# A change to a kernel

A Trainium2 kernel in Tile. Each change is traced through the code before it is run; then its result is given, and at the end why.

## The inputs

From the reference program:

~~~python
D_MODEL = 2048
BATCH = 1
SEQ = 1024
DEPTH = 1
N_MIXERS = 3
EXPAND = 2
D_INNER = EXPAND * D_MODEL
CHUNK = 128
A_GROUPS = 8
A_GROUP_DIM = D_INNER // A_GROUPS
B_GROUPS = 8
B_GROUP_DIM = D_INNER // B_GROUPS
POOL_WINDOWS = (2, 4, 8, 16)
C_GROUPS = len(POOL_WINDOWS)
C_GROUP_DIM = D_INNER // C_GROUPS
EPS = 1e-6
kernel_name = "hybrid_gmlp_fnet_pool_encoder"
_drawn_inputs = setup_inputs
def setup_inputs(seed: int = 0) -> dict:
    key = jax.random.key(seed)
    ks = jax.random.split(key, 20)
    na, nb, nc = _layers_of_kind(0), _layers_of_kind(1), _layers_of_kind(2)
    f32 = jnp.float32
    nrm = lambda k, shape, s: jax.random.normal(k, shape, f32) * s
    din = D_MODEL ** -0.5
    dout = D_INNER ** -0.5
    return {
        "x": jax.random.normal(ks[0], (BATCH, SEQ, D_MODEL), f32),
        "a_norm": 1.0 + nrm(ks[1], (na, D_MODEL), 0.05),
        "a_w_in": nrm(ks[2], (na, D_MODEL, 3 * D_INNER), din),
        "a_v_gain": 1.0 + nrm(ks[3], (na, D_INNER), 0.05),
        "a_w_s": nrm(ks[4], (na, A_GROUPS, CHUNK, CHUNK), 0.5 * CHUNK ** -0.5),
        "a_b_s": 1.0 + nrm(ks[5], (na, A_GROUPS, CHUNK), 0.1),
        "a_w_out": nrm(ks[6], (na, D_INNER, D_MODEL), dout),
        "b_norm": 1.0 + nrm(ks[7], (nb, D_MODEL), 0.05),
        "b_w_in": nrm(ks[8], (nb, D_MODEL, 2 * D_INNER), din),
        "b_w_mix": nrm(ks[9], (nb, B_GROUPS, B_GROUP_DIM, B_GROUP_DIM), B_GROUP_DIM ** -0.5),
        "b_w_out": nrm(ks[10], (nb, D_INNER, D_MODEL), dout),
        "c_norm": 1.0 + nrm(ks[11], (nc, D_MODEL), 0.05),
        "c_w_in": nrm(ks[12], (nc, D_MODEL, 2 * D_INNER), din),
        "c_w_mix": nrm(ks[13], (nc, C_GROUPS, C_GROUP_DIM, C_GROUP_DIM), C_GROUP_DIM ** -0.5),
        "c_scale": 1.0 + nrm(ks[14], (nc, D_INNER), 0.1),
        "c_w_out": nrm(ks[15], (nc, D_INNER, D_MODEL), dout),
        "final_norm": 1.0 + nrm(ks[16], (D_MODEL,), 0.05),
    }
def setup_inputs(seed=0):
    import zlib
    import numpy as np
    out = dict(_drawn_inputs(seed))
    spreads = {}
    factors = {'a_v_gain': 6.355}
    for name, (base, spread) in spreads.items():
        noise = np.random.default_rng([zlib.crc32(name.encode()), seed]).standard_normal(out[name].shape)
        drawn = base * np.exp(spread * noise) if base else spread * noise
        out[name] = __import__('jax').numpy.asarray(drawn.astype(out[name].dtype))
    for name, factor in factors.items():
        out[name] = (out[name] * factor).astype(out[name].dtype)
    return out
~~~

## The kernel

This version passes the check below.

~~~python
from contextlib import ExitStack
import concourse.bass as bass
import concourse.tile as tile
from concourse import mybir
from concourse._compat import with_exitstack
F32 = mybir.dt.float32
F32R = mybir.dt.float32r
AF = mybir.ActivationFunctionType
ALU = mybir.AluOpType
PSUM = bass.MemoryType.PSUM
DRAM = bass.MemoryType.DRAM
P = 128
EPS = 1e-6
A_OF = {1: (11, 1, 22), 2: (21, 1, 22), 3: (11,), 4: (22,), 5: (11, 1, 12), 6: (21, -1, 11), 7: (12, -1, 22)}
B_OF = {1: (11, 1, 22), 2: (11,), 3: (12, -1, 22), 4: (21, -1, 11), 5: (22,), 6: (11, 1, 12), 7: (21, 1, 22)}
IN_ORDER = (1, 2, 5, 4, 3, 7, 6)
OUT_ORDER = (3, 5, 2, 4, 1, 7, 6)
TO_C = {1: ((11, 1), (22, 1)), 2: ((21, 1), (22, -1)), 3: ((12, 1), (22, 1)), 4: ((11, 1), (21, 1)),
        5: ((12, 1), (11, -1)), 6: ((22, 1),), 7: ((11, 1),)}
DONE_AFTER = {3: (), 5: (12,), 2: (), 4: (21,), 1: (), 7: (11,), 6: (22,)}
@with_exitstack
def gmlp_kernel(ctx, tc, x, xT, g_in, w_in, gain, wsT, bsT, w_out, fnorm, out):
    nc = tc.nc
    S, D = x.shape
    E = w_out.shape[0]
    NCH = S // P
    HCH = NCH // 2
    HT = S // 2
    G = wsT.shape[0]
    C = E // G
    CB = C // P
    JI = D // P // 4
    JO = E // P // 4
    NV = G // 2
    AHEAD, LOADS = 2, 3
    main = ctx.enter_context(tc.tile_pool(name="main", bufs=1))
    ps = ctx.enter_context(tc.tile_pool(name="ps", bufs=1, space=PSUM))
    dram = ctx.enter_context(tc.tile_pool(name="dram", bufs=1, space=DRAM))
    SLOTS = {"big": 25, "hl": 6, "sum": 3, "ax": 16}
    def slot(tag, name, dt=F32):
        return main.tile([P, 2, C], dt, tag=tag, name=name, bufs=SLOTS[tag])
    def bank_set(n, name):
        return [ps.tile([P, 2, 512], F32, tag=f"set{n}_{t}", name=f"{name}_{t}") for t in range(2)]
    def const(shape, name):
        return main.tile(shape, F32, tag=name, name=name)
    g_sb = const([P, D // P], "g_sb")
    nc.gpsimd.dma_start(out=g_sb, in_=g_in)
    bs_sb = const([P, G], "bs_sb")
    nc.gpsimd.dma_start(out=bs_sb, in_=bsT)
    mhalf = const([P, NCH], "mhalf")
    nc.gpsimd.memset(mhalf, -0.5)
    ws_sb = const([P, G, P], "ws_sb")
    nc.gpsimd.dma_start(out=ws_sb, in_=wsT.rearrange("g q p -> q g p"))
    rv = const([P, NCH], "rv")
    ssv = const([P, NCH, G], "ssv")
    ssv_t = const([P, NCH], "ssv_t")
    def inv_rms(ss, width, r):
        m = main.tile([P, ss.shape[1]], F32, tag="m_inv", name="m_inv", bufs=2)
        nc.vector.tensor_scalar(out=m, in0=ss, scalar1=1.0 / width, scalar2=EPS, op0=ALU.mult, op1=ALU.add)
        nc.gpsimd.tensor_tensor(out=r, in0=m, in1=mhalf[:, : ss.shape[1]], op=ALU.pow)
    def split(raw, hi, lo):
        nc.scalar.activation(out=hi, in_=raw, func=AF.Copy)
        nc.vector.tensor_tensor(out=lo, in0=raw, in1=hi.bitcast(F32), op=ALU.subtract)
    def mm3(acc, ah, al, bh, bl, start, stop, on=False):
        nc.tensor.matmul(out=acc, lhsT=ah, rhs=bh, start=start, stop=False, skip_group_check=on)
        nc.tensor.matmul(out=acc, lhsT=ah, rhs=bl, start=False, stop=False, skip_group_check=on)
        nc.tensor.matmul(out=acc, lhsT=al, rhs=bh, start=False, stop=stop, skip_group_check=on)
    def combine(of, load, tag, name):
        if len(of) == 1:
            return load(of[0])
        a, b = load(of[0]), load(of[2])
        s = slot("sum", name)
        nc.vector.tensor_tensor(out=s, in0=a, in1=b, op=ALU.add if of[1] > 0 else ALU.subtract)
        return s
    strips = [((E + 2 * i * C), (E + (2 * i + 1) * C)) for i in range(NV)]
    strips += [(g * C, 2 * E + g * C) for g in range(G)]
    outs = [(0, C), (2 * C, 3 * C)]
    steps = [("in", s, p, j) for s in range(len(strips)) for p in IN_ORDER for j in range(JI)]
    n_in = len(steps)
    steps += [("out", s, p, j) for p in OUT_ORDER for s in range(len(outs)) for j in range(JO)]
    v_dram = [[dram.tile([P, HCH, C], F32, tag=f"v{g}_{h}", name=f"v{g}_{h}") for h in range(2)] for g in range(G)]
    y_dram = [[dram.tile([P, CB, HT], F32, tag=f"y{g}_{h}", name=f"y{g}_{h}") for h in range(2)] for g in range(G)]
    a_dram = {(p, j): [dram.tile([P, 2, HT], F32, tag=f"a{p}_{j}{l}", name=f"a{p}_{j}{l}") for l in "hl"]
              for p in IN_ORDER for j in range(JI)}
    wraw, yraw, wparts, aparts = {}, {}, {}, {}
    hx = {}
    def load_w(step, block):
        kind, s, p, j = step
        mat, cols, n = (w_in, strips, JI) if kind == "in" else (w_out, outs, JO)
        cached = kind == "in" and s > 0
        key = (kind, s, 0 if cached else p, block, j)
        if key not in wraw:
            k = ((block // 10 - 1) * n + j) * 2 * P
            col = cols[s][block % 10 - 1]
            wraw[key] = slot("big", "w_raw")
            nc.sync.dma_start(
                out=wraw[key], in_=mat[k:k + 2 * P, col:col + C].rearrange("(u p) c -> p u c", p=P))
        return wraw[key]
    def load_y(step, block):
        _, _, p, j = step
        key = (p, block, j)
        if key not in yraw:
            g, b = divmod(((block % 10 - 1) * JO + j) * 2, CB)
            yraw[key] = slot("big", "y_raw")
            nc.gpsimd.dma_start(out=yraw[key], in_=y_dram[g][block // 10 - 1][:, b:b + 2, :])
        return yraw[key]
    def prefetch(i):
        if i >= len(steps):
            return
        kind, s, p, j = step = steps[i]
        for block in B_OF[p][::2]:
            load_w(step, block)
        if kind == "in" and s > 0:
            parts = [slot("big", f"a_{l}", F32R) for l in ("hi", "lo")]
            for t, d in zip(parts, a_dram[p, j]):
                nc.sync.dma_start(out=t.bitcast(F32), in_=d)
            aparts[i] = parts
        if kind == "out" and s == 0:
            for block in A_OF[p][::2]:
                load_y(step, block)
    normal = set()
    def h_block(step, block):
        key = ((block % 10 - 1) * JI + step[3], block // 10 - 1)
        t = hx[key]
        if key not in normal:
            normal.add(key)
            for u in range(2):
                k = key[0] * 2 + u
                nc.vector.scalar_tensor_tensor(
                    out=t[:, u], in0=t[:, u], scalar=g_sb[:, k:k + 1], in1=r_b[:, key[1]],
                    op0=ALU.mult, op1=ALU.mult)
        return t
    def feed(i):
        if i >= len(steps):
            return
        kind, s, p, j = step = steps[i]
        first = kind == "in" and s == 0
        if first or (kind == "out" and s == 0):
            load = h_block if first else load_y
            raw = combine(A_OF[p], lambda b: load(step, b), "sum", "a_sum")
            parts = [slot("ax", f"a_{l}", F32R) for l in ("hi", "lo")]
            split(raw, *parts)
            aparts[i] = parts
            if first:
                for t, d in zip(parts, a_dram[p, j]):
                    nc.gpsimd.dma_start(out=d, in_=t.bitcast(F32))
        elif kind == "out":
            aparts[i] = aparts[i - JO]
        raw = combine(B_OF[p], lambda b: load_w(step, b), "sum", "w_sum")
        wparts[i] = [slot("hl", f"w_{l}", F32R) for l in ("hi", "lo")]
        split(raw, *wparts[i])
    todo = []
    def work(n):
        for _ in range(min(n, len(todo))):
            todo.pop(0)()
    ones = slot("sum", "ones")
    nc.vector.memset(ones[:, 0, :P], 1.0)
    ss_x = bank_set(0, "ss_x")[0]
    order_x = [(jj, h) for j in range(JI) for jj in (j, JI + j) for h in range(2)]
    for n, (jj, h) in enumerate(order_x):
        t = hx[jj, h] = slot("big", "x_t")
        nc.sync.dma_start(
            out=t, in_=xT[jj * 2 * P:(jj + 1) * 2 * P, h * HT:(h + 1) * HT].rearrange("(u p) c -> p u c", p=P))
        sq = slot("ax", "sq_x")
        nc.scalar.activation(out=sq, in_=t, func=AF.Square)
        for u in range(2):
            nc.tensor.matmul(out=ss_x[:, h], lhsT=ones[:, 0, :P], rhs=sq[:, u], start=n < 2 and u == 0,
                             stop=n >= len(order_x) - 2 and u == 1)
    for i in range(LOADS):
        prefetch(i)
    m_x, r_b, t_x = slot("ax", "m_x"), slot("sum", "r_b"), slot("ax", "t_x")
    nc.vector.tensor_scalar(out=m_x, in0=ss_x, scalar1=1.0 / D, scalar2=EPS, op0=ALU.mult, op1=ALU.add)
    nc.scalar.activation(out=t_x, in_=m_x, func=AF.Sqrt)
    nc.vector.reciprocal(out=r_b, in_=t_x)
    nc.vector.tensor_tensor(out=t_x, in0=r_b, in1=r_b, op=ALU.mult)
    nc.vector.scalar_tensor_tensor(out=t_x, in0=t_x, scalar=-0.5, in1=m_x, op0=ALU.mult, op1=ALU.mult)
    nc.vector.scalar_tensor_tensor(out=r_b, in0=t_x, scalar=1.5, in1=r_b, op0=ALU.add, op1=ALU.mult)
    def finish_v(g, half, t, v, gains):
        sq = slot("ax", "sq_v")
        for c in range(2):
            n = half * HCH + 2 * t + c
            nc.scalar.activation(out=sq[:, c], in_=v[:, c], func=AF.Square, accum_out=ssv[:, n, g:g + 1])
            nc.vector.tensor_tensor(out=v[:, c], in0=v[:, c], in1=gains[:, g % 2], op=ALU.mult)
        nc.gpsimd.dma_start(out=v_dram[g][half][:, 2 * t:2 * t + 2], in_=v)
    def finish_rv():
        nc.vector.tensor_reduce(out=ssv_t, in_=ssv, axis=mybir.AxisListType.X, op=ALU.add)
        inv_rms(ssv_t, E, rv)
    Q = 32
    spatial = {}
    def prepare_spatial(g, c):
        vr = slot("ax", "v_raw")
        h, t = divmod(c, 2)
        nc.gpsimd.dma_start(out=vr, in_=v_dram[g][h][:, 2 * t:2 * t + 2])
        vp = [slot("ax", f"v_{l}", F32R) for l in ("hi", "lo")]
        split(vr, *vp)
        if c % 2 == 0:
            spatial["w"] = slot("ax", "ws_hl", F32R).rearrange("p a (l b) -> p a l b", l=4)
        ws = spatial["w"]
        for u in range(2):
            n = 2 * c + u
            at = 2 * (c % 2) + u
            wh, wl = ws[:, 0, at], ws[:, 1, at]
            nc.scalar.activation(out=wh, in_=ws_sb[:, g], func=AF.Copy, scale=rv[:, n:n + 1])
            nc.vector.scalar_tensor_tensor(
                out=wl, in0=ws_sb[:, g], scalar=rv[:, n:n + 1], in1=wh.bitcast(F32),
                op0=ALU.mult, op1=ALU.subtract)
            spatial[n] = wh, wl, vp[0][:, u], vp[1][:, u]
    def apply_spatial(g, n_set, prod):
        for half in range(2):
            banks = bank_set(n_set, f"sv{g}_{half}")
            for m in range(HCH):
                sv = banks[m // 2][:, m % 2]
                wh, wl, vh, vl = spatial[half * HCH + m]
                mm3(sv, wh, wl, vh, vl, True, True)
                y = prod[half][m // 2][:, m % 2]
                nc.vector.scalar_tensor_tensor(
                    out=y, in0=sv, scalar=bs_sb[:, g:g + 1], in1=y, op0=ALU.add, op1=ALU.mult)
            for t in range(2):
                todo.append(lambda half=half, t=t: finish_y(g, half, t, prod[half][t], 0))
                todo.append(lambda half=half, t=t: finish_y(g, half, t, prod[half][t], 1))
    yts = {}
    def finish_y(g, half, t, y, c):
        if c == 0:
            yts[0] = slot("ax", "y_t").rearrange("p a (b c) -> p (a b) c", c=2 * P)
        yt = yts[0]
        yv = y[:, c].rearrange("t (b q c) -> t b q c", b=CB, q=P // Q)
        for i in range(P // Q):
            for q in range(P // Q):
                nc.vector.transpose(
                    out=yt[q * Q:(q + 1) * Q, :, c * P + i * Q:c * P + (i + 1) * Q],
                    in_=yv[i * Q:(i + 1) * Q, :, q, :])
        if c == 1:
            nc.gpsimd.dma_start(out=y_dram[g][half][:, :, 2 * t * P:2 * (t + 1) * P], in_=yt)
    def products(i, banks, fresh):
        _, _, p, j = steps[i]
        (ah, al), (bh, bl) = aparts[i], wparts[i]
        last = j == (JI if i < n_in else JO) - 1
        for u in range(2):
            for m in range(HCH):
                t = slice(m * P, (m + 1) * P)
                mm3(banks[m // 2][:, m % 2], ah[:, u, t], al[:, u, t], bh[:, u], bl[:, u],
                    fresh and j == 0 and u == 0, last and u == 1, not fresh)
    def advance(i):
        prefetch(i + LOADS)
        feed(i + AHEAD)
    for i in range(AHEAD):
        feed(i)
    i = 0
    pending = None
    for s in range(len(strips)):
        is_v = s < NV
        g = s - NV
        a, b = s % 2, (s + 1) % 2
        sets, cs, gains = {}, {}, None
        if is_v:
            gains = slot("ax", "gain_b")
            nc.gpsimd.dma_start(
                out=gains.rearrange("p a b -> p (a b)"),
                in_=gain[:, 2 * s * C:2 * (s + 1) * C].broadcast_to([P, 2 * C]))
        def act(block, t, src, s=s, g=g, is_v=is_v, cs=cs, gains=gains):
            half, n = block // 10 - 1, block % 10 - 1
            d = cs[block][t]
            nc.scalar.activation(out=d, in_=src, func=AF.Gelu_apprx_tanh if is_v or n == 0 else AF.Silu)
            if is_v:
                todo.append(lambda: finish_v(2 * s + n, half, t, d, gains))
            elif block in (11, 22):
                u = cs[10 * (half + 1) + 1][t]
                gt = cs[10 * (half + 1) + 2][t]
                todo.append(lambda: nc.vector.tensor_tensor(out=u, in0=u, in1=gt, op=ALU.mult))
        def end_of(p, banks, cs=cs, act=act):
            for t in range(2):
                if p == 1:
                    if t == 0:
                        cs[22] = [slot("ax", f"u{t}") for t in range(2)]
                    todo.append(lambda t=t: nc.scalar.activation(out=cs[22][t], in_=banks[t], func=AF.Copy))
                elif p in (2, 5):
                    todo.append(lambda t=t: nc.vector.tensor_tensor(
                        out=cs[22][t], in0=cs[22][t], in1=banks[t], op=ALU.subtract))
                elif p in (4, 3):
                    block = 21 if p == 4 else 12
                    if t == 0:
                        cs[block] = [slot("ax", f"c{block}_{t}") for t in range(2)]
                    todo.append(lambda t=t, block=block: act(block, t, banks[t]))
                else:
                    block = 11 if p == 7 else 22
                    if t == 0 and p == 7:
                        cs[11] = [slot("ax", f"c11_{t}") for t in range(2)]
                    def last(t=t, block=block):
                        nc.vector.tensor_tensor(out=cs[block][t], in0=cs[22][t], in1=banks[t], op=ALU.add)
                        act(block, t, cs[block][t])
                    todo.append(last)
        for p in IN_ORDER:
            fresh = p in (1, 2, 5)
            if fresh:
                sets[p] = bank_set(b if p == 2 else a, f"m{p}")
            chain = sets[{4: 2, 7: 2, 3: 5, 6: 5}.get(p, p)]
            if p == 2 and pending is not None:
                apply_spatial(*pending)
                pending = None
            for j in range(JI):
                advance(i)
                products(i, chain, fresh)
                if p == 1 and s > NV:
                    prepare_spatial(g - 1, j)
                work(3)
                i += 1
            end_of(p, chain)
            if p == 2 and s == NV:
                todo.append(finish_rv)
        if not is_v:
            pending = g, a ^ 1 if s + 1 == len(strips) else a, [[cs[11][t] for t in range(2)], [cs[21][t] for t in range(2)]]
    NB = D // C
    sso = [main.tile([P, HCH, NB], F32, tag=f"sso{h}", name=f"sso{h}") for h in range(2)]
    acc = {}
    fn_b = []
    finished = []
    def init_acc(s, block):
        if (s, block) in acc:
            return
        acc[s, block] = [slot("big", f"o{block}_{t}") for t in range(2)]
        col = outs[s][block % 10 - 1]
        for t in range(2):
            r0 = ((block // 10 - 1) * HCH + 2 * t) * P
            nc.gpsimd.dma_start(
                out=acc[s, block][t], in_=x[r0:r0 + 2 * P, col:col + C].rearrange("(u p) c -> p u c", p=P))
    def add_to(s, p, t, banks):
        for block, sign in TO_C[p]:
            d = acc[s, block][t]
            nc.vector.tensor_tensor(out=d, in0=d, in1=banks[t], op=ALU.add if sign > 0 else ALU.subtract)
    def squares(s, block, t):
        n = outs[s][block % 10 - 1] // C
        h = block // 10 - 1
        sq = slot("sum", "sq_o")
        for c in range(2):
            nc.scalar.activation(out=sq[:, c], in_=acc[s, block][t][:, c], func=AF.Square,
                                 accum_out=sso[h][:, 2 * t + c, n:n + 1])
    def times_fn(s, block, t):
        n = outs[s][block % 10 - 1] // C
        for c in range(2):
            d = acc[s, block][t][:, c]
            nc.vector.tensor_tensor(out=d, in0=d, in1=fn_b[n // 2][:, n % 2], op=ALU.mult)
    def finish_rows(h, m):
        ss = main.tile([P, 1], F32, tag="ss", name="ss", bufs=4)
        ro = main.tile([P, 1], F32, tag="ro", name="ro", bufs=4)
        nc.vector.tensor_reduce(out=ss, in_=sso[h][:, m], axis=mybir.AxisListType.X, op=ALU.add)
        inv_rms(ss, D, ro)
        r0 = (h * HCH + m) * P
        for s in range(2):
            for n in range(2):
                block = 10 * (h + 1) + n + 1
                d = acc[s, block][m // 2][:, m % 2]
                if n == 0:
                    nc.vector.tensor_scalar(out=d, in0=d, scalar1=ro, scalar2=None, op0=ALU.mult)
                else:
                    nc.scalar.activation(out=d, in_=d, func=AF.Copy, scale=ro)
                col = outs[s][n]
                nc.sync.dma_start(out=out[r0:r0 + P, col:col + C], in_=d)
    n_set = a ^ 1
    if pending is not None:
        work(len(todo))
        for c in range(HCH):
            prepare_spatial(G - 1, c)
        apply_spatial(pending[0], n_set, pending[2])
        pending = None
    for p in OUT_ORDER:
        for s in range(len(outs)):
            n_set ^= 1
            banks = bank_set(n_set, f"o{p}_{s}")
            last = p == OUT_ORDER[-1] and s == 1
            for j in range(JO):
                if j == JO // 2:
                    for block, _ in TO_C[p]:
                        init_acc(s, block)
                    if p == OUT_ORDER[-1] and s == 0:
                        for n in range(2):
                            fn_b.append(slot("ax", f"fn_b{n}"))
                            nc.gpsimd.dma_start(
                                out=fn_b[n].rearrange("p a b -> p (a b)"),
                                in_=fnorm[:, 2 * n * C:2 * (n + 1) * C].broadcast_to([P, 2 * C]))
                        for s_, block in finished:
                            for t in range(2):
                                todo.append(lambda s_=s_, block=block, t=t: times_fn(s_, block, t))
                        for m in range(HCH):
                            todo.append(lambda m=m: finish_rows(0, m))
                advance(i)
                products(i, banks, True)
                work(2)
                i += 1
            for t in range(2):
                todo.append(lambda p=p, s=s, t=t, banks=banks: add_to(s, p, t, banks))
            for block in DONE_AFTER[p]:
                finished.append((s, block))
                for t in range(2):
                    todo.append(lambda s=s, block=block, t=t: squares(s, block, t))
                    if p == OUT_ORDER[-1]:
                        todo.append(lambda s=s, block=block, t=t: times_fn(s, block, t))
    work(len(todo))
    for m in range(HCH):
        finish_rows(1, m)
def kernel(**inputs):
    import numpy as _np
    import concourse.bacc as _bacc
    import concourse.tile as _tile
    from concourse import mybir as _mybir
    from concourse.bass_utils import run_bass_kernel_spmd as _run
    x = _np.asarray(inputs["x"])[0]
    d = x.shape[1]
    laid = {
        "x": x,
        "xT": x.T,
        "g_in": _np.asarray(inputs["a_norm"])[0].reshape(d // P, P).T,
        "w_in": _np.asarray(inputs["a_w_in"])[0],
        "gain": _np.asarray(inputs["a_v_gain"]),
        "wsT": _np.asarray(inputs["a_w_s"])[0].transpose(0, 2, 1),
        "bsT": _np.asarray(inputs["a_b_s"])[0].T,
        "w_out": _np.asarray(inputs["a_w_out"])[0],
        "fnorm": _np.asarray(inputs["final_norm"]).reshape(1, d),
    }
    nc = _bacc.Bacc("TRN2", target_bir_lowering=False, num_devices=1)
    arrays, args = {}, []
    for name, a in laid.items():
        a = _np.ascontiguousarray(a)
        arrays[f"in_{name}"] = a
        args.append(nc.dram_tensor(f"in_{name}", a.shape, _mybir.dt.from_np(a.dtype), kind="ExternalInput").ap())
    args.append(nc.dram_tensor("out", x.shape, _mybir.dt.float32, kind="ExternalOutput").ap())
    with _tile.TileContext(nc) as tc:
        gmlp_kernel(tc, *args)
    r = _run(nc, [arrays], core_ids=[0])
    return r.results[0]["out"].reshape(inputs["x"].shape)
~~~

## The check

Each version is built for the chip and then run in the instruction-level simulator with its race detector on. The run must end, and the outputs must be finite and agree with the reference within bounds. A version can fail by a data race, a semaphore race, a deadlock, NaN or inf, wrong values, a read of memory that it has not written, or a refusal by the build. The simulator fills memory that was never written with NaN and refuses most reads of bytes that still belong to an earlier tile. Tile gives a tile its slot at its first write; tiles of one tag take their slots in the order in which the code first writes them, while other ready work may be reordered; a deadlock over slots is found when the kernel is built.

## Change 1, to the kernel above

~~~diff
--- before.py
+++ after.py
@@ -101,6 +101,8 @@
         key = (p, block, j)
         if key not in yraw:
             g, b = divmod(((block % 10 - 1) * JO + j) * 2, CB)
+            if g == G - 1 and pairs_of_y[0] < 4 * G:
+                work_all()
             yraw[key] = slot("big", "y_raw")
             nc.gpsimd.dma_start(out=yraw[key], in_=y_dram[g][block // 10 - 1][:, b:b + 2, :])
         return yraw[key]
@@ -119,17 +121,32 @@
             for block in A_OF[p][::2]:
                 load_y(step, block)
     normal = set()
-    def h_block(step, block):
+    def h_block(step, block, us=(0, 1)):
         key = ((block % 10 - 1) * JI + step[3], block // 10 - 1)
         t = hx[key]
-        if key not in normal:
-            normal.add(key)
-            for u in range(2):
+        for u in us:
+            if key + (u,) not in normal:
+                normal.add(key + (u,))
                 k = key[0] * 2 + u
                 nc.vector.scalar_tensor_tensor(
                     out=t[:, u], in0=t[:, u], scalar=g_sb[:, k:k + 1], in1=r_b[:, key[1]],
                     op0=ALU.mult, op1=ALU.mult)
         return t
+    def feed_first():
+        step = steps[0]
+        (a1, _, a2), (b1, _, b2) = A_OF[step[2]], B_OF[step[2]]
+        aparts[0] = [slot("ax", f"a_{l}", F32R) for l in ("hi", "lo")]
+        wparts[0] = [slot("hl", f"w_{l}", F32R) for l in ("hi", "lo")]
+        w1, w2 = load_w(step, b1), load_w(step, b2)
+        ws, hs = slot("sum", "w_sum"), slot("sum", "a_sum")
+        nc.vector.tensor_tensor(out=ws, in0=w1, in1=w2, op=ALU.add)
+        split(ws, *wparts[0])
+        for u in range(2):
+            t1, t2 = h_block(step, a1, (u,)), h_block(step, a2, (u,))
+            nc.vector.tensor_tensor(out=hs[:, u], in0=t1[:, u], in1=t2[:, u], op=ALU.add)
+            split(hs[:, u], *[t[:, u] for t in aparts[0]])
+        for t, d in zip(aparts[0], a_dram[step[2], 0]):
+            nc.gpsimd.dma_start(out=d, in_=t.bitcast(F32))
     def feed(i):
         if i >= len(steps):
             return
@@ -138,7 +155,8 @@
         if first or (kind == "out" and s == 0):
             load = h_block if first else load_y
             raw = combine(A_OF[p], lambda b: load(step, b), "sum", "a_sum")
-            parts = [slot("ax", f"a_{l}", F32R) for l in ("hi", "lo")]
+            tag = "big" if kind == "out" and p == OUT_ORDER[0] and j >= JO - 3 else "ax"
+            parts = [slot(tag, f"a_{l}", F32R) for l in ("hi", "lo")]
             split(raw, *parts)
             aparts[i] = parts
             if first:
@@ -149,13 +167,21 @@
         raw = combine(B_OF[p], lambda b: load_w(step, b), "sum", "w_sum")
         wparts[i] = [slot("hl", f"w_{l}", F32R) for l in ("hi", "lo")]
         split(raw, *wparts[i])
-    todo = []
-    def work(n):
-        for _ in range(min(n, len(todo))):
-            todo.pop(0)()
-    ones = slot("sum", "ones")
-    nc.vector.memset(ones[:, 0, :P], 1.0)
-    ss_x = bank_set(0, "ss_x")[0]
+    soon, later = [], []
+    def work(us=2.8):
+        while soon or (later and us > 0):
+            cost, what = (soon or later).pop(0)
+            us -= cost
+            what()
+    def work_all():
+        while soon or later:
+            work(1e9)
+    ones = slot("ax", "ones")
+    nc.vector.memset(ones, 1.0)
+    eye = ones[:, 1, :P]
+    nc.gpsimd.affine_select(
+        out=eye, in_=ones[:, 0, :P], pattern=[[-1, P]], compare_op=ALU.is_equal, fill=0.0, base=0, channel_multiplier=1)
+    ss_x, r_ps = bank_set(1, "ss_x")
     order_x = [(jj, h) for j in range(JI) for jj in (j, JI + j) for h in range(2)]
     for n, (jj, h) in enumerate(order_x):
         t = hx[jj, h] = slot("big", "x_t")
@@ -163,34 +189,47 @@
             out=t, in_=xT[jj * 2 * P:(jj + 1) * 2 * P, h * HT:(h + 1) * HT].rearrange("(u p) c -> p u c", p=P))
         sq = slot("ax", "sq_x")
         nc.scalar.activation(out=sq, in_=t, func=AF.Square)
-        for u in range(2):
-            nc.tensor.matmul(out=ss_x[:, h], lhsT=ones[:, 0, :P], rhs=sq[:, u], start=n < 2 and u == 0,
-                             stop=n >= len(order_x) - 2 and u == 1)
+        nc.vector.tensor_tensor(out=sq[:, 0], in0=sq[:, 0], in1=sq[:, 1], op=ALU.add)
+        nc.tensor.matmul(out=ss_x[:, h], lhsT=ones[:, 0, :P], rhs=sq[:, 0], start=n < 2, stop=n >= len(order_x) - 2)
     for i in range(LOADS):
         prefetch(i)
-    m_x, r_b, t_x = slot("ax", "m_x"), slot("sum", "r_b"), slot("ax", "t_x")
-    nc.vector.tensor_scalar(out=m_x, in0=ss_x, scalar1=1.0 / D, scalar2=EPS, op0=ALU.mult, op1=ALU.add)
-    nc.scalar.activation(out=t_x, in_=m_x, func=AF.Sqrt)
-    nc.vector.reciprocal(out=r_b, in_=t_x)
-    nc.vector.tensor_tensor(out=t_x, in0=r_b, in1=r_b, op=ALU.mult)
-    nc.vector.scalar_tensor_tensor(out=t_x, in0=t_x, scalar=-0.5, in1=m_x, op0=ALU.mult, op1=ALU.mult)
-    nc.vector.scalar_tensor_tensor(out=r_b, in0=t_x, scalar=1.5, in1=r_b, op0=ALU.add, op1=ALU.mult)
-    def finish_v(g, half, t, v, gains):
-        sq = slot("ax", "sq_v")
-        for c in range(2):
-            n = half * HCH + 2 * t + c
-            nc.scalar.activation(out=sq[:, c], in_=v[:, c], func=AF.Square, accum_out=ssv[:, n, g:g + 1])
-            nc.vector.tensor_tensor(out=v[:, c], in0=v[:, c], in1=gains[:, g % 2], op=ALU.mult)
-        nc.gpsimd.dma_start(out=v_dram[g][half][:, 2 * t:2 * t + 2], in_=v)
+    by_chunk = "p a (b c) -> p (a b) c"
+    d_x = slot("ax", "d_x")
+    dv = d_x.rearrange(by_chunk, c=P)
+    eyes = eye.rearrange("p (a c) -> p a c", a=1).broadcast_to([P, NCH, P])
+    nc.vector.tensor_tensor(out=dv, in0=ss_x.rearrange(by_chunk, c=P), in1=eyes, op=ALU.mult)
+    ss_t = const([P, NCH], "ss_t")
+    rx = const([P, NCH], "rx")
+    nc.vector.tensor_reduce(out=ss_t, in_=dv, axis=mybir.AxisListType.X, op=ALU.add)
+    inv_rms(ss_t, D, rx)
+    r_b = slot("sum", "r_b")
+    for h in range(2):
+        for n in range(HCH):
+            nc.vector.tensor_scalar(
+                out=d_x[:, h, n * P:(n + 1) * P], in0=eye, scalar1=rx[:, h * HCH + n:h * HCH + n + 1], scalar2=None,
+                op0=ALU.mult)
+        nc.tensor.matmul(out=r_ps[:, h], lhsT=ones[:, 0, :P], rhs=d_x[:, h], start=True, stop=True)
+        nc.scalar.activation(out=r_b[:, h], in_=r_ps[:, h], func=AF.Copy)
+    def finish_v(g, half, t, c, v, gains):
+        if c == 0:
+            sqs[0] = slot("ax", "sq_v")
+        n = half * HCH + 2 * t + c
+        nc.scalar.activation(out=sqs[0][:, c], in_=v[:, c], func=AF.Square, accum_out=ssv[:, n, g:g + 1])
+        nc.vector.tensor_tensor(out=v[:, c], in0=v[:, c], in1=gains[:, g % 2], op=ALU.mult)
+        if c == 1:
+            nc.gpsimd.dma_start(out=v_dram[g][half][:, 2 * t:2 * t + 2], in_=v)
+    sqs = {}
     def finish_rv():
         nc.vector.tensor_reduce(out=ssv_t, in_=ssv, axis=mybir.AxisListType.X, op=ALU.add)
         inv_rms(ssv_t, E, rv)
     Q = 32
     spatial = {}
+    def load_v(g, c):
+        h, t = divmod(c, 2)
+        spatial["v", c] = slot("ax", "v_raw")
+        nc.gpsimd.dma_start(out=spatial["v", c], in_=v_dram[g][h][:, 2 * t:2 * t + 2])
     def prepare_spatial(g, c):
-        vr = slot("ax", "v_raw")
-        h, t = divmod(c, 2)
-        nc.gpsimd.dma_start(out=vr, in_=v_dram[g][h][:, 2 * t:2 * t + 2])
+        vr = spatial.pop(("v", c))
         vp = [slot("ax", f"v_{l}", F32R) for l in ("hi", "lo")]
         split(vr, *vp)
         if c % 2 == 0:
@@ -205,53 +244,67 @@
                 out=wl, in0=ws_sb[:, g], scalar=rv[:, n:n + 1], in1=wh.bitcast(F32),
                 op0=ALU.mult, op1=ALU.subtract)
             spatial[n] = wh, wl, vp[0][:, u], vp[1][:, u]
-    def apply_spatial(g, n_set, prod):
-        for half in range(2):
-            banks = bank_set(n_set, f"sv{g}_{half}")
-            for m in range(HCH):
-                sv = banks[m // 2][:, m % 2]
-                wh, wl, vh, vl = spatial[half * HCH + m]
-                mm3(sv, wh, wl, vh, vl, True, True)
-                y = prod[half][m // 2][:, m % 2]
-                nc.vector.scalar_tensor_tensor(
-                    out=y, in0=sv, scalar=bs_sb[:, g:g + 1], in1=y, op0=ALU.add, op1=ALU.mult)
-            for t in range(2):
-                todo.append(lambda half=half, t=t: finish_y(g, half, t, prod[half][t], 0))
-                todo.append(lambda half=half, t=t: finish_y(g, half, t, prod[half][t], 1))
+    def apply_spatial(g, half, n_set, prod):
+        banks = bank_set(n_set, f"sv{g}_{half}")
+        for m in range(HCH):
+            sv = banks[m // 2][:, m % 2]
+            wh, wl, vh, vl = spatial[half * HCH + m]
+            mm3(sv, wh, wl, vh, vl, True, True)
+            y = prod[m // 2][:, m % 2]
+            nc.vector.scalar_tensor_tensor(
+                out=y, in0=sv, scalar=bs_sb[:, g:g + 1], in1=y, op0=ALU.add, op1=ALU.mult)
+        for m in range(HCH):
+            for part in range(P // Q):
+                later.append((1.2, lambda m=m, part=part: finish_y(g, half, m, part, prod[m // 2])))
+    def spatial_step(k, g, cs, n_set):
+        for c, at in enumerate((0, 1, 4, 6)):
+            if k == at:
+                load_v(g, c)
+        for c, at in enumerate((2, 3, 6, 8)):
+            if k == at:
+                prepare_spatial(g, c)
+        if k in (6, 10):
+            work(0)
+            half = k // 10
+            apply_spatial(g, half, n_set[half], cs[11 + 10 * half])
     yts = {}
-    def finish_y(g, half, t, y, c):
-        if c == 0:
+    def finish_y(g, half, m, i, y):
+        t, c = divmod(m, 2)
+        if c == 0 and i == 0:
             yts[0] = slot("ax", "y_t").rearrange("p a (b c) -> p (a b) c", c=2 * P)
         yt = yts[0]
         yv = y[:, c].rearrange("t (b q c) -> t b q c", b=CB, q=P // Q)
-        for i in range(P // Q):
-            for q in range(P // Q):
-                nc.vector.transpose(
-                    out=yt[q * Q:(q + 1) * Q, :, c * P + i * Q:c * P + (i + 1) * Q],
-                    in_=yv[i * Q:(i + 1) * Q, :, q, :])
-        if c == 1:
+        for q in range(P // Q):
+            nc.vector.transpose(
+                out=yt[q * Q:(q + 1) * Q, :, c * P + i * Q:c * P + (i + 1) * Q],
+                in_=yv[i * Q:(i + 1) * Q, :, q, :])
+        if c == 1 and i == P // Q - 1:
             nc.gpsimd.dma_start(out=y_dram[g][half][:, :, 2 * t * P:2 * (t + 1) * P], in_=yt)
-    def products(i, banks, fresh):
+            pairs_of_y[0] += 1
+    pairs_of_y = [0]
+    def products(i, banks, fresh, ms=range(4)):
         _, _, p, j = steps[i]
         (ah, al), (bh, bl) = aparts[i], wparts[i]
         last = j == (JI if i < n_in else JO) - 1
         for u in range(2):
-            for m in range(HCH):
+            for m in ms:
                 t = slice(m * P, (m + 1) * P)
                 mm3(banks[m // 2][:, m % 2], ah[:, u, t], al[:, u, t], bh[:, u], bl[:, u],
                     fresh and j == 0 and u == 0, last and u == 1, not fresh)
     def advance(i):
         prefetch(i + LOADS)
         feed(i + AHEAD)
-    for i in range(AHEAD):
+    feed_first()
+    for i in range(1, AHEAD):
         feed(i)
     i = 0
-    pending = None
+    before = None
     for s in range(len(strips)):
         is_v = s < NV
         g = s - NV
         a, b = s % 2, (s + 1) % 2
         sets, cs, gains = {}, {}, None
+        mixing = g, cs, (b, a)
         if is_v:
             gains = slot("ax", "gain_b")
             nc.gpsimd.dma_start(
@@ -262,25 +315,26 @@
             d = cs[block][t]
             nc.scalar.activation(out=d, in_=src, func=AF.Gelu_apprx_tanh if is_v or n == 0 else AF.Silu)
             if is_v:
-                todo.append(lambda: finish_v(2 * s + n, half, t, d, gains))
+                for c in range(2):
+                    later.append((0.7, lambda c=c: finish_v(2 * s + n, half, t, c, d, gains)))
             elif block in (11, 22):
                 u = cs[10 * (half + 1) + 1][t]
                 gt = cs[10 * (half + 1) + 2][t]
-                todo.append(lambda: nc.vector.tensor_tensor(out=u, in0=u, in1=gt, op=ALU.mult))
+                soon.append((1.2, lambda: nc.vector.tensor_tensor(out=u, in0=u, in1=gt, op=ALU.mult)))
         def end_of(p, banks, cs=cs, act=act):
             for t in range(2):
                 if p == 1:
                     if t == 0:
                         cs[22] = [slot("ax", f"u{t}") for t in range(2)]
-                    todo.append(lambda t=t: nc.scalar.activation(out=cs[22][t], in_=banks[t], func=AF.Copy))
+                    soon.append((0, lambda t=t: nc.scalar.activation(out=cs[22][t], in_=banks[t], func=AF.Copy)))
                 elif p in (2, 5):
-                    todo.append(lambda t=t: nc.vector.tensor_tensor(
-                        out=cs[22][t], in0=cs[22][t], in1=banks[t], op=ALU.subtract))
+                    soon.append((1.2, lambda t=t: nc.vector.tensor_tensor(
+                        out=cs[22][t], in0=cs[22][t], in1=banks[t], op=ALU.subtract)))
                 elif p in (4, 3):
                     block = 21 if p == 4 else 12
                     if t == 0:
                         cs[block] = [slot("ax", f"c{block}_{t}") for t in range(2)]
-                    todo.append(lambda t=t, block=block: act(block, t, banks[t]))
+                    soon.append((0, lambda t=t, block=block: act(block, t, banks[t])))
                 else:
                     block = 11 if p == 7 else 22
                     if t == 0 and p == 7:
@@ -288,27 +342,26 @@
                     def last(t=t, block=block):
                         nc.vector.tensor_tensor(out=cs[block][t], in0=cs[22][t], in1=banks[t], op=ALU.add)
                         act(block, t, cs[block][t])
-                    todo.append(last)
+                    soon.append((1.2, last))
         for p in IN_ORDER:
             fresh = p in (1, 2, 5)
             if fresh:
                 sets[p] = bank_set(b if p == 2 else a, f"m{p}")
             chain = sets[{4: 2, 7: 2, 3: 5, 6: 5}.get(p, p)]
-            if p == 2 and pending is not None:
-                apply_spatial(*pending)
-                pending = None
             for j in range(JI):
                 advance(i)
+                if not is_v and p in (7, 6):
+                    spatial_step(4 * IN_ORDER.index(p) + j - 20, *mixing)
+                elif p == 1 and s > NV:
+                    spatial_step(8 + j, *before)
                 products(i, chain, fresh)
-                if p == 1 and s > NV:
-                    prepare_spatial(g - 1, j)
-                work(3)
+                work()
                 i += 1
             end_of(p, chain)
             if p == 2 and s == NV:
-                todo.append(finish_rv)
-        if not is_v:
-            pending = g, a ^ 1 if s + 1 == len(strips) else a, [[cs[11][t] for t in range(2)], [cs[21][t] for t in range(2)]]
+                work_all()
+                finish_rv()
+        before = mixing
     NB = D // C
     sso = [main.tile([P, HCH, NB], F32, tag=f"sso{h}", name=f"sso{h}") for h in range(2)]
     acc = {}
@@ -327,16 +380,16 @@
         for block, sign in TO_C[p]:
             d = acc[s, block][t]
             nc.vector.tensor_tensor(out=d, in0=d, in1=banks[t], op=ALU.add if sign > 0 else ALU.subtract)
-    def squares(s, block, t):
+    def squares(s, block, t, cs=(0, 1)):
         n = outs[s][block % 10 - 1] // C
         h = block // 10 - 1
         sq = slot("sum", "sq_o")
-        for c in range(2):
+        for c in cs:
             nc.scalar.activation(out=sq[:, c], in_=acc[s, block][t][:, c], func=AF.Square,
                                  accum_out=sso[h][:, 2 * t + c, n:n + 1])
-    def times_fn(s, block, t):
+    def times_fn(s, block, t, cs=(0, 1)):
         n = outs[s][block % 10 - 1] // C
-        for c in range(2):
+        for c in cs:
             d = acc[s, block][t][:, c]
             nc.vector.tensor_tensor(out=d, in0=d, in1=fn_b[n // 2][:, n % 2], op=ALU.mult)
     def finish_rows(h, m):
@@ -355,13 +408,7 @@
                     nc.scalar.activation(out=d, in_=d, func=AF.Copy, scale=ro)
                 col = outs[s][n]
                 nc.sync.dma_start(out=out[r0:r0 + P, col:col + C], in_=d)
-    n_set = a ^ 1
-    if pending is not None:
-        work(len(todo))
-        for c in range(HCH):
-            prepare_spatial(G - 1, c)
-        apply_spatial(pending[0], n_set, pending[2])
-        pending = None
+    n_set = a
     for p in OUT_ORDER:
         for s in range(len(outs)):
             n_set ^= 1
@@ -379,24 +426,36 @@
                                 in_=fnorm[:, 2 * n * C:2 * (n + 1) * C].broadcast_to([P, 2 * C]))
                         for s_, block in finished:
                             for t in range(2):
-                                todo.append(lambda s_=s_, block=block, t=t: times_fn(s_, block, t))
+                                later.append((1.4, lambda s_=s_, block=block, t=t: times_fn(s_, block, t)))
                         for m in range(HCH):
-                            todo.append(lambda m=m: finish_rows(0, m))
+                            later.append((1.2, lambda m=m: finish_rows(0, m)))
+                if p == OUT_ORDER[0] and s == 0 and j < 3:
+                    spatial_step(8 + j, *before)
                 advance(i)
-                products(i, banks, True)
-                work(2)
+                if not last or j < JO - 2:
+                    products(i, banks, True)
+                work()
                 i += 1
+            if last:
+                work_all()
+                for m in range(HCH):
+                    for ii in (i - 2, i - 1):
+                        products(ii, banks, True, (m,))
+                    block = DONE_AFTER[p][0]
+                    d = acc[s, block][m // 2][:, m % 2]
+                    nc.vector.tensor_tensor(out=d, in0=d, in1=banks[m // 2][:, m % 2], op=ALU.add)
+                    squares(s, block, m // 2, (m % 2,))
+                    times_fn(s, block, m // 2, (m % 2,))
+                    finish_rows(1, m)
+                continue
             for t in range(2):
-                todo.append(lambda p=p, s=s, t=t, banks=banks: add_to(s, p, t, banks))
+                soon.append((1.2 * len(TO_C[p]), lambda p=p, s=s, t=t, banks=banks: add_to(s, p, t, banks)))
             for block in DONE_AFTER[p]:
                 finished.append((s, block))
                 for t in range(2):
-                    todo.append(lambda s=s, block=block, t=t: squares(s, block, t))
+                    soon.append((0, lambda s=s, block=block, t=t: squares(s, block, t)))
                     if p == OUT_ORDER[-1]:
-                        todo.append(lambda s=s, block=block, t=t: times_fn(s, block, t))
-    work(len(todo))
-    for m in range(HCH):
-        finish_rows(1, m)
+                        later.append((1.4, lambda s=s, block=block, t=t: times_fn(s, block, t)))
 def kernel(**inputs):
     import numpy as _np
     import concourse.bacc as _bacc
~~~

### Trace

1. Hunks in order.
- `load_y` gains a `work_all()` guard on `pairs_of_y`.
- `h_block` takes `us`, and `feed_first` replaces `feed(0)`.
- `feed` puts the first output product's parts for j >= 5 in "big".
- `todo` becomes `soon` and `later`, with costs.
- `ones` moves from "sum" to "ax" and gains an identity `eye`. The x statistics move to set 1, go through a diagonal, `inv_rms` and a broadcast matmul, and use new consts `ss_t` and `rx`.
- `finish_v` and `finish_y` are cut into smaller pieces.
- The spatial work runs from `spatial_step`, half 0 in set b and half 1 in set a.
- The last output product defers its last two steps and finishes row block by row block.

2. Statistics. `order_x` alternates h, so `start=n < 2` opens bank h once each and the last two n close them. `sq[:, 0]` holds the sum over u before its matmul reads it. Every partition of `ss_x` then holds the token sums. `affine_select` computes p - i == 0, keeps 1 there and fills 0, reading plane 0 and writing plane 1 of a tile fully written by `memset(ones, 1.0)`. `dv` is [128, 8, 128], and times `eyes` keeps c = p; the reduce gives `ss_t[p, n]` for token 128n+p. `rx` is its inverse rms. Column `h * HCH + n` scales `eye` into `d_x`, and the ones matmul spreads the value over all rows. The multiply has one PSUM input (`ss_x`) and one SBUF input, so the Trainium skill's rule of at most one PSUM tensor input (PSUM page) holds. GpSimd touches only SBUF here. `r_b` is fully written for h = 0 and 1.

3. `feed_first`. p = 1 has A (11,+,22) and B (11,+,22), so two `add`s are right. `normal` keys are (jj, h, u), so each half tile is scaled once, and later `feed` calls with the default `us` do not repeat it. "sum" holds `r_b`, `ws`, `hs`: 3 of 3. The next `a_sum` waits for `ws`, which its own split frees. `load_w` finds the prefetched keys.

4. Is a PSUM chain overwritten before its evacuation? Every `work` drains `soon` first. p=2's subtraction runs in p=5 j=0, before p=4 adds to the same chain. p=5's runs in p=4 j=0, before p=3. p=4's runs in p=3 j=0, before p=7. p=3's runs in p=7 j=0, before p=6. Each partial is read in time.

5. `spatial_step`. k = 0..3 falls in p=7, 4..7 in p=6, 8..11 in the next p=1. At k=6 `work(0)` has nothing left, because p=7's `last`, `act` and gate product all ran in p=6 j=0, so `cs[11]` is ready. Set b was evacuated there too. At k=10, `cs[21]` was finished in p=1 j=0. Its set is the old a, whose p=6 chain was read in that same `work`; the new strip first writes it at p=2. `prepare_spatial(g, 2)` before half 0's apply writes only spatial[4], spatial[5] and a new "w"; spatial[0..3] keep their own views. For s=11, a=1 and b=0: half 0 takes set 0, output product one takes `n_set = 1 ^ 1 = 0`, half 1 takes set 1, next used by output s=1. No overlap.

6. `rv` and v. `work_all()` at s=4, p=2 runs any `finish_v` of strip 3 still left before `finish_rv`, and the first reader is k=2 in p=7 of s=4. All 64 `ssv` columns are written. `sqs[0]` is shared, but `later` is first in, first out with c=0 then c=1, so pieces do not mix.

7. "ax" slots, usual gated strip. At p=6 j=2: cs22 2, c21 2, c11 2, two v pairs 4, ws 1, raw2 1 = 12. raw3 makes 13, the third pair 15; raw2 goes and the new ws makes 15. Apply frees 5. Earlier y tasks: 32 pieces at up to 3 a step are gone by p=5 j=2, so none overlap. Peak 15 of 16.

8. "ax", last strip. At p=6 j=2 `advance` first feeds output step 0, 2 tiles: 14. raw3 is 15, v hi 16, v lo 17. Is this a cycle? The slot can come from the pairs of c=0 and 1, whose readers are half 0's matmuls. Those need set 0, already evacuated, and nothing of the third pair. TensorE can run them while the lo write waits.

9. Output j=0: cs22 2, c21 2, c11 2, raw3 1, pair 2, ws 1, outputs 0 and 1 4, y_t 1 = 15; the fourth pair makes 17. What frees one? `last` for block 22 and its gate product are later in code, yet write no new "ax" tile and need only p=6's banks. Other ready work may go ahead, so cs22's 2 slots return. Then 14; output 2 gives 16. Output 3 needs 2: pieces 7 and 8 release c11[0] and y_t, and half 1's matmuls release 5, none depending on output 3. Then out0..4 10, c21 2, c11[1] 1, y_t 2 = 15. From j=5 the parts go to "big". No cycle closes, though this is tight.

10. "big" in that product: acc 8 by s=1, parts 6, w and y for three steps 9: 23 of 25. The in-strip w cache is gone by j=3.

11. y reads. p=3 reads groups 0..3, long written. p=5 reads g=7 first for j=6, prefetched at output step 19. The pieces of group 7 finish near step 10: 10 left, then 7, then 23 falling by 3, with one step spent on add_to. The guard covers any shortfall, 32 pairs being 8 groups x 4. Groups 4..6 come earlier in the queue.

12. End. For p=6, s=1, steps j=6 and 7 are skipped, then run per m with (i-2, i-1); each m owns one bank, started at j=0. "hl" needs 4 of 6. `work_all()` first finishes whatever is left of the rows of half 0 and the s=0 block 22. `TO_C[6]` is only (22,+), so a single add is right. `squares` precedes `times_fn`; the other blocks' squares ran through `soon` before their gain. fn_b with the last parts reaches 18 "ax" tiles, relieved by s=1 j=0 products in the other set. Those are not among the deferred ones.

13. Space. 50 slots of 4096 bytes make 204800, `ws_sb` brings 208896, and about 3,900 bytes of about 212,800 remain. Small tiles, at most 256 bytes each and about twenty in count, total about 0.94 KiB, of which `ss_t` and `rx` add 64 bytes. It fits.

14. Weighing. No wrong index, unread partial or unwritten read was found. The riskiest point is "ax" in output j=0, closed by `soon.append((1.2, last))`, whose work frees cs22 without a new slot. A slot deadlock is the remaining risk. The forecast is a pass.

Verdict before the run: it passes the check (chance of passing: 84 in 100).

### Result

The version passed the check. It also gave the right result on a Trainium2 chip.

## Why change 1 passed

A near version deadlocked:

~~~text
DeadlockException: Deadlock detected!
Tile v_hi_14406 (needed by I-14408, InstActivation from kernel.py::62) is waiting for a slot of tag 'ax' of pool 'main' (bufs=16); all of that tag's slots are held by a_hi_14168, a_hi_14208, a_hi_14263, a_hi_14319, a_hi_14370, a_lo_14169, a_lo_14209, a_lo_14264, a_lo_14320, a_lo_14371, c11_0_14084, c11_1_14085, c21_0_13802, c21_1_13803, v_raw_14404, ws_hl_14359.
Tile w_hi_14621 (needed by I-14623, InstActivation from kernel.py::62) is waiting for a slot of tag 'hl' of pool 'main' (bufs=6); all of that tag's slots are held by w_hi_14462, w_hi_14523, w_hi_14573, w_lo_14463, w_lo_14524, w_lo_14574.
[cut]
~~~

From that version to this one (the hunks that bear on the fault; 4 others are left out):

~~~diff
--- before.py
+++ after.py
@@ -156,5 +156,6 @@
             load = h_block if first else load_y
             raw = combine(A_OF[p], lambda b: load(step, b), "sum", "a_sum")
-            parts = [slot("ax", f"a_{l}", F32R) for l in ("hi", "lo")]
+            tag = "big" if kind == "out" and p == OUT_ORDER[0] and j >= JO - 3 else "ax"
+            parts = [slot(tag, f"a_{l}", F32R) for l in ("hi", "lo")]
             split(raw, *parts)
             aparts[i] = parts
@@ -222,8 +225,10 @@
     Q = 32
     spatial = {}
+    def load_v(g, c):
+        h, t = divmod(c, 2)
+        spatial["v", c] = slot("ax", "v_raw")
+        nc.gpsimd.dma_start(out=spatial["v", c], in_=v_dram[g][h][:, 2 * t:2 * t + 2])
     def prepare_spatial(g, c):
-        vr = slot("ax", "v_raw")
-        h, t = divmod(c, 2)
-        nc.gpsimd.dma_start(out=vr, in_=v_dram[g][h][:, 2 * t:2 * t + 2])
+        vr = spatial.pop(("v", c))
         vp = [slot("ax", f"v_{l}", F32R) for l in ("hi", "lo")]
         split(vr, *vp)
@@ -252,4 +257,15 @@
             for part in range(P // Q):
                 later.append((1.2, lambda m=m, part=part: finish_y(g, half, m, part, prod[m // 2])))
+    def spatial_step(k, g, cs, n_set):
+        for c, at in enumerate((0, 1, 4, 6)):
+            if k == at:
+                load_v(g, c)
+        for c, at in enumerate((2, 3, 6, 8)):
+            if k == at:
+                prepare_spatial(g, c)
+        if k in (6, 10):
+            work(0)
+            half = k // 10
+            apply_spatial(g, half, n_set[half], cs[11 + 10 * half])
     yts = {}
     def finish_y(g, half, m, i, y):
@@ -289,4 +305,5 @@
         a, b = s % 2, (s + 1) % 2
         sets, cs, gains = {}, {}, None
+        mixing = g, cs, (b, a)
         if is_v:
             gains = slot("ax", "gain_b")
@@ -332,17 +349,12 @@
                 sets[p] = bank_set(b if p == 2 else a, f"m{p}")
             chain = sets[{4: 2, 7: 2, 3: 5, 6: 5}.get(p, p)]
-            if p == 2 and pending is not None:
-                work(0)
-                apply_spatial(g - 1, 0, b, pending[0])
-                apply_spatial(g - 1, 1, a, pending[1])
-                pending = None
             for j in range(JI):
                 advance(i)
+                if not is_v and p in (7, 6):
+                    spatial_step(4 * IN_ORDER.index(p) + j - 20, *mixing)
+                elif p == 1 and s > NV:
+                    spatial_step(8 + j, *before)
                 products(i, chain, fresh)
-                if p == 1 and s > NV:
-                    prepare_spatial(g - 1, j)
-                    work(0.8)
-                else:
-                    work()
+                work()
                 i += 1
             end_of(p, chain)
@@ -350,6 +362,5 @@
                 work_all()
                 finish_rv()
-        if not is_v:
-            pending = [[cs[11][t] for t in range(2)], [cs[21][t] for t in range(2)]]
+        before = mixing
     NB = D // C
     sso = [main.tile([P, HCH, NB], F32, tag=f"sso{h}", name=f"sso{h}") for h in range(2)]
@@ -419,12 +430,6 @@
                         for m in range(HCH):
                             later.append((1.2, lambda m=m: finish_rows(0, m)))
-                if pending is not None and j < 3:
-                    prepare_spatial(G - 1, j)
-                if pending is not None and j == 3:
-                    prepare_spatial(G - 1, j)
-                    work(0)
-                    for half in range(2):
-                        apply_spatial(G - 1, half, n_set ^ 1, pending[half])
-                    pending = None
+                if p == OUT_ORDER[0] and s == 0 and j < 3:
+                    spatial_step(8 + j, *before)
                 advance(i)
                 if not last or j < JO - 2:
~~~

The tightest place is tag "ax" while the last group's spatial work meets the first output product. That product's `a_hi`/`a_lo` stay live until s = 1, through `aparts[i] = aparts[i - JO]`.

The near version called `prepare_spatial(G - 1, j)` for j = 0 to 3, and at j = 3 five output pairs had already been fed. The message counts 10 parts, `c11` 2, `c21` 2, `v_raw_14404` and `ws_hl_14359`: 16 of 16. `v_hi_14406` had no slot. The `finish_y` pieces still have to read `c11`/`c21`, and their `y_t` is written after `v_hi` in tag order. The parts wait for the s = 1 products. The full "hl" tag blocks those: by the order of the numbers its three pairs belong to output steps 5 to 7, whose own parts come after `v_hi` in tag "ax", and `w_hi_14621` belongs to s = 1, j = 0.

Here `if k == at: prepare_spatial(g, c)` with `(2, 3, 6, 8)` puts three pairs inside strip 11 and the fourth at output j = 0, before `advance(i)`. Only two output pairs, 4 tiles, are then fed. Half 0 is applied at k = 6, so its transposes start early. The `tag = "big" ... j >= JO - 3` line limits "ax" to five pairs, 10 tiles, leaving 6 for `c11`, `c21` and `y_t`. Either line alone is not run.

The rule, slots given at first write in code order within a tag, is in the stated check; the message shows the full tag.

The trace in hindsight. Steps 8 and 9 decided it. Their counts, and the 12 of step 7 on which they build, recount correctly: 12, then 15 and 17 in the last strip, then 17 before relief and 15 with five output pairs. Steps 10, 11 and 13 recount too: at most 23 of 25 in "big", 32 pairs of y, about 3,900 bytes left.

Step 14 credits `soon.append((1.2, last))`, which frees cs22. In the printed hunks, the early `spatial_step` calls and the "big" tag are the changes that bear on this place, and steps 8 and 9 used both.

Steps 8, 9 and 12 (18 "ax" tiles relieved by s = 1 products) relied on ready work being moved ahead, an unseen schedule. The pass settles that no slot deadlock follows. The chip result was reported right separately.

To carry over. When a change moves work across the boundary between two phases that share a slot tag, list the live tiles at each first write in code order, counting operands kept for a later reuse such as `aparts[i - JO]`.
